# A change to a kernel

A Trainium2 kernel in Tile. Each change is traced through the code before it is run; then its result is given, and at the end why.

## The inputs

From the reference program:

~~~python
D_MODEL = 1024
BATCH = 1
SEQ = 2048
DEPTH = 1
N_Q_HEADS = 16
N_KV_HEADS = 2
HEAD_DIM = 64
Q_GROUP = N_Q_HEADS // N_KV_HEADS
ATTN_WIDTH = N_Q_HEADS * HEAD_DIM
KV_WIDTH = N_KV_HEADS * HEAD_DIM
WINDOW = 128
BLOCK = 128
NEG_INF = -1e30
NUM_BUCKETS = 32
MAX_DISTANCE = 128
POOL_WINDOWS = (2, 4, 8, 16)
N_POOL_GROUPS = 4
POOL_WIDTH = D_MODEL
POOL_GROUP_WIDTH = POOL_WIDTH // N_POOL_GROUPS
DEEPNORM_ALPHA = (2 * DEPTH) ** 0.25
DEEPNORM_BETA = (8 * DEPTH) ** -0.25
LN_EPS = 1e-5
SPLITS = (ATTN_WIDTH, KV_WIDTH, KV_WIDTH, ATTN_WIDTH, POOL_WIDTH, POOL_WIDTH, D_MODEL, D_MODEL)
IN_WIDTH = sum(SPLITS)
kernel_name = "hybrid_swa_sink_pool_deepnorm_adaln"
_drawn_inputs = setup_inputs
def setup_inputs(seed: int = 0) -> dict:
    key = jax.random.key(seed)
    ks = jax.random.split(key, 16)
    f32 = jnp.float32
    n = lambda k, shape: jax.random.normal(k, shape, f32)
    return {
        "x": n(ks[0], (BATCH, SEQ, D_MODEL)),
        "c": n(ks[1], (BATCH, D_MODEL)),
        "rel_bias": 0.5 * n(ks[2], (NUM_BUCKETS, N_Q_HEADS)),
        "w_ada": 0.1 * D_MODEL ** -0.5 * n(ks[3], (DEPTH, D_MODEL, 3 * D_MODEL)),
        "b_ada": 0.01 * n(ks[4], (DEPTH, 3 * D_MODEL)),
        "w_in": D_MODEL ** -0.5 * n(ks[5], (DEPTH, D_MODEL, IN_WIDTH)),
        "sinks": n(ks[6], (DEPTH, N_Q_HEADS)),
        "w_pool_mix": POOL_GROUP_WIDTH ** -0.5 * n(ks[7], (DEPTH, N_POOL_GROUPS, POOL_GROUP_WIDTH, POOL_GROUP_WIDTH)),
        "pool_scale": 1.0 + 0.1 * n(ks[8], (DEPTH, POOL_WIDTH)),
        "w_attn_proj": DEEPNORM_BETA * ATTN_WIDTH ** -0.5 * n(ks[9], (DEPTH, ATTN_WIDTH, D_MODEL)),
        "w_pool_proj": DEEPNORM_BETA * POOL_WIDTH ** -0.5 * n(ks[10], (DEPTH, POOL_WIDTH, D_MODEL)),
        "w_out": DEEPNORM_BETA * D_MODEL ** -0.5 * n(ks[11], (DEPTH, D_MODEL, D_MODEL)),
        "ln_gain": 1.0 + 0.02 * n(ks[12], (DEPTH, D_MODEL)),
        "ln_bias": 0.02 * n(ks[13], (DEPTH, D_MODEL)),
    }
def setup_inputs(seed=0):
    import zlib
    import numpy as np
    out = dict(_drawn_inputs(seed))
    spreads = {}
    factors = {'c': 4.439,
     'rel_bias': 8.0,
     'w_ada': 4.447,
     'b_ada': 8.0,
     'sinks': 8.0,
     'pool_scale': 7.063,
     'w_attn_proj': 3.191,
     'ln_gain': 2.89,
     'ln_bias': 2.747}
    for name, (base, spread) in spreads.items():
        noise = np.random.default_rng([zlib.crc32(name.encode()), seed]).standard_normal(out[name].shape)
        drawn = base * np.exp(spread * noise) if base else spread * noise
        out[name] = __import__('jax').numpy.asarray(drawn.astype(out[name].dtype))
    for name, factor in factors.items():
        out[name] = (out[name] * factor).astype(out[name].dtype)
    return out
~~~

## The kernel

This version passes the check below. Parts that the changes do not touch are left out, as marked.

~~~python
import math
from contextlib import ExitStack
import numpy as np
import concourse.bass as bass
import concourse.tile as tile
from concourse import mybir
from concourse.masks import make_identity
from concourse._compat import with_exitstack
F32 = mybir.dt.float32
F32R = mybir.dt.float32r
AF = mybir.ActivationFunctionType
ALU = mybir.AluOpType
PSUM = bass.MemoryType.PSUM
DRAM = bass.MemoryType.DRAM
P = 128
D = 1024
S = 2048
KT = D // P
CH = 512
NCH = S // CH
NB = CH // P
HEADS = 16
HD = 64
# ... lines 24 to 47 left out
def kernel_body(
# ... lines 49 to 55 left out
    wadat: bass.AP,
    wada: bass.AP,
# ... lines 58 to 61 left out
    mix: bass.AP,
    pscale: bass.AP,
    wap: bass.AP,
    wpp: bass.AP,
    wout: bass.AP,
    gain: bass.AP,
    lnb: bass.AP,
    out: bass.AP,
):
    nc = tc.nc
    pe, act, dve, pool, sp = (Ordered(tc, e) for e in (nc.tensor, nc.scalar, nc.vector, nc.gpsimd, nc.sync))
    dp = ctx.enter_context(tc.tile_pool(name="dp", bufs=1, space=DRAM))
    cp = ctx.enter_context(tc.tile_pool(name="cp", bufs=1))
    ps = ctx.enter_context(tc.tile_pool(name="ps", bufs=1, space=PSUM))
# ... lines 76 to 82 stand in the diff
    psc = cp.tile([P, KT], F32, name="psc")
    carry = cp.tile([P, KT, 16], F32, name="carry")
    fix = cp.tile([P, 4, 16], F32, name="fix")
    mhalf = cp.tile([P, 1], F32, name="mhalf")
    warm = cp.tile([P, 1], F32, name="warm")
    wmix_d = dp.tile([KT, P, 2, KT, P], F32, name="wmix_d")
    e_d = dp.tile([HEADS, ET], F32, name="e_d")
    e_rep = dp.tile([P, HEADS, ET], F32, name="e_rep")
    gate_d = dp.tile([KT, P], F32, name="gate_d")
    set_names = ("B11", "T1", "T2", "B21", "T3", "B22", "T4", "B12")
    def set_store(name):
        return {n: dp.tile([2, P, 2, CH], F32, name=f"{name}_{n}") for n in set_names}
    def split_store(name):
        return {n: dp.tile([4, P, 2, CH], F32, name=f"{name}_{n}_split") for n in set_names}
    b12_d = dp.tile([2, P, 2, CH], F32, name="b12_d")
# ... lines 98 to 102 left out
    gates_d = {n: dp.tile([2, KT, 2, P, CH], F32, name=f"{n}_d") for n in ("ag", "pg", "ma", "mp")}
    y_d = dp.tile([S // P, P, KT, P], F32, name="y_d")
    def as32(ap):
        return ap.bitcast(F32)
    def low(engine, dst, src, hi):
        engine.tensor_tensor(dst, src, as32(hi), ALU.subtract)
    def mm(*args, **kw):
        pe.matmul(*args, **kw)
    def mm3(acc, whi, wlo, uhi, ulo, start, stop, **kw):
        mm(acc, whi, uhi, start=start, stop=False, **kw)
        mm(acc, whi, ulo, start=False, stop=False, **kw)
        mm(acc, wlo, uhi, start=False, stop=stop, **kw)
    def bank(tag="mm"):
        return ps.tile([P, CH], F32, tag=tag, bufs={"mm": 4, "lg": 2, "pt": 1, "pv": 1}[tag], name=tag)
    class Pools:
        def __init__(self, name, **bufs):
            self.name, self.bufs = name, bufs
        def __enter__(self):
            self.stack = ExitStack()
            self.t = self.stack.enter_context(tc.tile_pool(name=self.name, bufs=1, reuse_waits="tile"))
# ... lines 123 to 125 left out
        def weights(self):
            return wp.tile([P, 3, CH], F32, tag="W", bufs=2, name="W")
        def last(self, own):
            return (self.t if own else wp).tile([P, CH], F32, tag="A22", bufs=2, name="A22")
        def split(self):
            return wp.tile([P, D], F32R, tag="wset", bufs=4, name="w_set")
        def spare(self, dt=F32):
            return self.t.tile([P, D], dt, tag="spare", bufs=self.bufs["spare"], name="spare")
        def c(self, name="c", dt=F32, tag="c"):
            return self.t.tile([P, CH], dt, tag=tag, bufs=self.bufs[tag], name=name)
        def p(self, name):
            return self.c(name, tag="p")
    def split_set(name, i, src, n=1, eng=None):
        a, d = eng or (nc.scalar, nc.vector)
        t = sets[name]
        dst = t[:, i : i + n]
        hi, lo = dst[:, :, 0, :], dst[:, :, 1, :]
# ... lines 143 to 146 left out
    def build(ph, name, half, src):
        r = ph.spare()
        nc.sync.dma_start(r, src[half].rearrange("p a b -> p (a b)"))
        split_set(name, 2 * half, r.rearrange("p (a b) -> p a b", a=2), 2)
    def fill_set(name, half, src, eng=None):
        dst = as32(sets[name][:, 2 * half : 2 * half + 2])
        (eng or nc.sync).dma_start(dst, src[2 * half : 2 * half + 2].rearrange("i p h c -> p i h c"))
    def put(store, name, i, src):
        sp.dma_start(store[name][i // 2, :, i % 2, :], src)
    def kept_parts(ph, dst, src):
# ... lines 157 to 161 left out
        def keep():
            for h in range(2):
                sp.dma_start(dst[:, h, :], as32(t[h]))
        return split, keep
    def sums_to(ph, store, i, load, work, b12):
# ... lines 167 to 169 left out
        def fetch():
            b.extend((ph.spare(), ph.spare()))
            for r in range(2):
                load(b[r], r)
        def sub(out, a, c):
            return lambda: pool.tensor_tensor(x(*out), x(*a), x(*c), ALU.subtract)
        todo = [(0, fetch), (3, lambda: work(b[0], 0)), (3.5, lambda: work(b[1], 1))]
        todo += [(at, sub(*z)) for at, z in (
# ... lines 178 to 182 left out
        for at, name, z in (
            (4, "B11", (0, 0)), (4.7, "B12", (0, 1)), (5.4, "B21", (1, 0)), (6.1, "B22", (1, 1)),
            (8.5, "T1", (0, 1)), (10, "T2", (1, 1)), (11.5, "T4", (1, 0)), (13, "T3", (0, 0)),
        ):
            if b12 or name != "B12":
                split, keep = kept_parts(ph, store[name][i], lambda z=z: x(*z))
                todo += [(at, split), (at + 1, keep)]
        return sorted(todo, key=lambda t: t[0])
    def resplit(ph, name, half):
        r = []
        def fetch():
            r.append(ph.spare())
            sp.dma_start(r[0], ain_d[0][name][half].rearrange("p a b -> p (a b)"))
        todo = [(0, fetch)]
        for j in range(2):
            split, keep = kept_parts(ph, ain0_d[name][2 * half + j], lambda j=j: r[0][:, j * CH : (j + 1) * CH])
            todo += [(3 + j, split), (4 + j, keep)]
        return todo
    class Quad:
        def __init__(self, srcs, consume):
            self.srcs, self.consume = srcs, consume
        def load(self, ph, own, q=nc.sync, e=nc.gpsimd):
            self.w, self.a22 = ph.weights(), ph.last(own)
            x = self.w
# ... lines 207 to 221 stand in the diff
            return self.w[:, 0:2]
        def third(self):
            return self.w[:, 0:3:2]
    def halves(hi, lo):
        return [(hi[:, x * CH : (x + 1) * CH], lo[:, x * CH : (x + 1) * CH]) for x in range(2)]
    def by_two(t):
        return t.rearrange("p (a c) -> p a c", a=2)
    def pair_split(ph, raw, a=nc.scalar, d=nc.vector):
        hi, lo = ph.split(), ph.split()
        a.copy(by_two(hi), raw)
        low(d, by_two(lo), raw, by_two(hi))
        return halves(hi, lo)
    def half_split(ph, raw):
        s = ph.split()
# ... lines 236 to 239 left out
    def product(acc, w, name, first=False, i0=0, i1=4):
        t = sets[name]
        hi, lo = w
        for i in range(i0, i1):
            cols = slice(i * P, (i + 1) * P)
            mm3(
                acc,
                hi[:, cols],
                lo[:, cols],
                t[:, i, 0, :],
                t[:, i, 1, :],
                first and i == 0,
# ... lines 252 to 254 left out
    def front(ph, q, tick):
        w = pair_split(ph, q.first())
        q.mid()
        a, b = bank(), bank()
        product(a, w[0], "B11", True)
        tick()
        product(b, w[1], "T1", True)
        tick()
        return a, b, None, None
    def back(ph, grp, opened, nxt, own, tick):
        st = []
        for q, (a, b, c, w) in zip(grp, opened):
# ... lines 267 to 269 left out
            if w is None:
                w = pair_split(ph, q.second())
                q.late()
            if c is None:
                c = bank("lg")
                product(c, w[1], "T2", True)
            tick()
            nc.vector.tensor_tensor(u2, c, u2, ALU.add)
            nc.gpsimd.tensor_tensor(p5, p5, u2, ALU.add)
            product(a, w[0], "B21")
            tick()
            q.consume(ph, 0, 0, a)
            st.append((q, b, c, u2, p5))
        for x, (q, b, c, u2, p5) in enumerate(st):
            w = pair_split(ph, q.third())
            if x < len(nxt):
                nxt[x].load(ph, own)
            product(c, w[1], "T3", True)
            tick()
            nc.vector.tensor_tensor(p5, c, p5, ALU.add)
            q.consume(ph, 1, 1, p5)
            product(b, w[0], "B22")
            tick()
            c12 = ph.c("c12")
            nc.vector.tensor_tensor(c12, b, u2, ALU.add)
            q.consume(ph, 0, 1, c12)
        for q in nxt[len(st) :]:
            q.load(ph, own)
        for q, b, c, u2, p5 in st:
            w = half_split(ph, q.a22)
            product(c, w, "T4")
            tick()
            nc.vector.tensor_tensor(u2, c, u2, ALU.add)
            q.consume(ph, 1, 0, u2)
    now, due = [0], []
    def defer(ticks, f):
        due.append((now[0] + ticks, len(due), f))
# ... lines 307 to 311 left out
    def ring(ph, groups, opened, hooks, nxt, after):
        pos = [0, 0]
        def tick():
            for f in hooks.get((pos[0], pos[1]), ()):
                f()
            for f in hooks.get((pos[0] - len(groups), pos[1]), ()):
# ... lines 318 to 321 left out
        for gi, grp in enumerate(groups):
            pos[:] = [gi, 0]
            own = gi % 2 == 0 and gi + 1 < len(groups)
            back(ph, grp, opened, (groups + [nxt])[gi + 1], own, tick)
            if gi + 1 < len(groups):
                opened = [front(ph, q, tick) for q in groups[gi + 1]]
# ... lines 328 to 331 left out
    def steps(hooks, groups, start, todo):
        sizes = [5 * len(g) + 2 * len(n) for g, n in zip(groups, groups[1:] + [[]])]
        for offset, f in todo:
            gi, at = 0, int(start + offset)
            while at >= sizes[gi]:
                at -= sizes[gi]
                gi += 1
            hooks.setdefault((gi, at), []).append(f)
    PLAN = (
        (0, "B11", 0), (1, "B11", 1), (2, "T1", 0), (4, "T1", 1), (5, "T2", 0), (6, "T2", 1), (8, "B21", 0),
        (9, "B21", 1), (11, "T3", 0), (12, "T3", 1), (14, "B22", 0), (15, "B22", 1), (17, "T4", 0), (18, "T4", 1),
# ... lines 343 to 348 left out
    def planned(hooks, ph, store, last):
        for p, name, half in PLAN:
            if (p < 14) != last:
                continue
            key = (-1, p) if last else (0, p - 14)
            hooks.setdefault(key, []).append(lambda name=name, half=half: set_half(ph, name, half, store))
        return hooks
    def kv_quad(s):
        vts = []
        def consume(ph, mi, t, src):
            if mi == 0:
                take_k(s, t, src)
            else:
                vt = ph.c("vt")
                nc.scalar.copy(vt, src)
                vts.append((t, vt))
        def turn(i):
            if s > 0 and i == 0:
                nc.vector.tensor_copy(vv[:, 0], vv[:, 2 * NB])
            turn_v(*vts[i])
        return Quad((win[TK], win[TV]), consume), turn
    def gate_quad(s, name, base, m, kind):
        def consume(ph, mi, t, src):
            g = ph.c("sig")
            nc.scalar.activation(g, src, AF.Sigmoid)
            if kind == "silu":
                nc.vector.tensor_tensor(g, g, src, ALU.mult)
            elif kind == "scaled":
                nc.vector.scalar_tensor_tensor(g, src, psc[:, m + mi : m + mi + 1], g, ALU.mult, ALU.mult)
            defer(2, lambda: sp.dma_start(gates_d[name][s, m + mi, t], g))
        return Quad((win[base + m], win[base + m + 1]), consume)
    def wide(ph, i):
        return ph.t.tile([P, D], F32, tag=f"wide{i}", bufs=1, name=f"wide{i}")
    def attn_quad(s, m):
        def consume(ph, mi, t, src):
# ... lines 384 to 388 left out
            nc.vector.tensor_tensor(ta[k][:, t * CH : (t + 1) * CH], src, g, ALU.mult)
        return Quad((wap[m], wap[m + 1]), consume)
    def pool_quad(s, m):
        def consume(ph, mi, t, src):
            g = ph.c("gp")
            nc.sync.dma_start(g, gates_d["mp"][s, m + mi, t])
            nc.vector.tensor_tensor(g, src, g, ALU.mult)
            dst = ta[m + mi][:, t * CH : (t + 1) * CH]
            nc.gpsimd.tensor_tensor(dst, g, dst, ALU.add)
            k = 8 * s + 4 * t
            nc.gpsimd.dma_start(
                y_d[k : k + 4, :, m + mi, :].rearrange("s p q -> p s q"), dst.rearrange("p (s q) -> p s q", s=4)
# ... lines 401 to 403 left out
    def load_z(ph, row):
        if row < S // P:
            zs[row] = [wide(ph, 2 + row % 6), 0]
            sp.dma_start(zs[row][0], xr[row * P : (row + 1) * P, :])
    def norm_row(ph, row, z):
        def small(name):
            return ph.t.tile([P, 1], F32, tag=name, bufs=2, name=name)
        total, mean, down, rs = (small(x) for x in ("total", "mean", "down", "rs"))
        def sums():
            act.activation(z, z, AF.Copy, accum_out=total)
        def squares():
            dve.tensor_scalar(mean, total, 1.0 / D, None, ALU.mult)
            dve.tensor_scalar(down, total, -1.0 / D, None, ALU.mult)
            act.activation(ph.spare(), z, AF.Square, bias=down, accum_out=rs)
        def power():
            dve.tensor_scalar(rs, rs, 1.0 / D, EPS, ALU.mult, ALU.add)
            pool.tensor_tensor(rs, rs, mhalf, ALU.pow)
            dve.scalar_tensor_tensor(z, z, mean, vec["gain"], ALU.subtract, ALU.mult)
        def scale():
            dve.scalar_tensor_tensor(z, z, rs, vec["lnb"], ALU.mult, ALU.add)
# ... lines 424 to 426 left out
        for at, f in ((1, sums), (2, squares), (3, power), (4, scale), (5, store)):
# ... lines 428 to 437 left out
    def turn_v(t, vt):
# ... lines 439 to 441 left out
        dst = vv[:, 1 + NB * t : 1 + NB * (t + 1)]
# ... lines 443 to 445 left out
    def take_k(s, t, kp):
# ... lines 447 to 449 left out
        for kv in range(2):
            src = kp[kv * HD : kv * HD + HD, :]
            for half in (kv, 1 - kv):
                dst = kk[half * HD : half * HD + HD, kv, :, c0 : c0 + CH]
# ... lines 454 to 474 left out
    def projection(us):
        acc = bank()
        def part(w, k0, k1):
            hi, lo = w
            for k in range(k0, k1):
                u = us[k // 4][:, k % 4]
                cols = slice(k * P, (k + 1) * P)
# ... lines 482 to 496 left out
    def attention(ph, s, q0, nxt):
# ... lines 498 to 546 left out
        def pool_diff(m, cur, acc):
            pl = cur[:, 16:]
# ... lines 549 to 554 left out
        def finish(kind, store, m, t, src, gate):
# ... lines 556 to 569 left out
            b11, t1, b21 = kept[kind, 0, 0], kept[kind, 0, 1], kept[kind, 1, 0]
# ... lines 571 to 576 left out
        def score_mms(j, b, q, qs):
            k0 = P if s == 0 and b == 0 else 0
            lg = bank("lg").rearrange("p (h k) -> p h k", h=2)
            for h in range(2):
                for hl in range(2):
                    mm(
                        lg[:, h, k0:],
                        qs[:, h, q * P : (q + 1) * P],
                        kk[:, j // 4, hl, b * P + k0 : (b + 2) * P],
# ... lines 586 to 588 left out
            return lg, k0
        def turn_mms(L, k0):
            pt = ps.tile([P, 2, 2, P], F32, tag="pt", bufs=1, name="pt")
            for hf in range(k0 // P, 2):
                for h in range(2):
                    pe.transpose(pt[:, hf, h, :], L[:, h, hf * P : (hf + 1) * P], ident)
            return pt
        def value_mms(j, b, k0, pth, ptl):
            pv = bank("pv")[:, 0 : 2 * P].rearrange("p (h q) -> p h q", h=2)
            todo = [(hf, x) for hf in range(k0 // P, 2) for x in (pth, ptl)]
            for n, (hf, x) in enumerate(todo):
                mm(pv, vv[:, b + hf, j // 4, :], x[:, hf], start=n == 0, stop=n == len(todo) - 1)
            return pv
        slots = []
        for j in range(KT):
            slots += [("mix", j, 0), ("mix", j, 1)]
            if j + 1 < KT:
                slots += [("q", j + 1, 0), ("q", j + 1, 1)]
        N = KT * 2 * NB
        U = 2 * NB
        def stage(kind, half, t):
            return tp.tile([P, CH], F32, tag=f"{kind}{half}{t}", bufs=1, name=f"{kind}{half}{t}")
# ... lines 611 to 613 left out
        tiles = {0: fetch(*slots[0][:2])}
        parts, accs, sums = {}, {}, {}
        lgs, exps, Ls, pvs, outs, ags, pgs = {}, {}, {}, {}, {}, {}, {}
        opened = []
# ... lines 618 to 620 left out
        def early_hi(x, which):
            hi, lo = ph.split(), ph.split()
            pre[x, which] = hi, lo
            act.copy(by_two(hi), nxt_group[x].first())
        def early_lo(x, which):
            hi, lo = pre[x, which]
            low(dve, by_two(lo), nxt_group[x].first(), by_two(hi))
            if which:
                nxt_group[x].late()
        def pair(x, which):
            return halves(*pre[x, which])
        def fill_one(n):
            x = (n - 60) // 2 if n < 64 else (n - 64) // 2
            if n < 64:
                if n % 2 == 0:
                    opened.append([bank(), bank(), None, None])
                k = (n - 60) % 3 == 0
                product(opened[x][k], pair(x, 0)[k], "T1" if k else "B11", True)
            elif n % 2 == 0 and x < 2:
                opened[x][2:] = [bank("lg"), pair(x, 1)]
                product(opened[x][2], pair(x, 1)[1], "T2", True)
        for n in range(N + 5):
            j, t, b = n // U, n // NB % 2, n % NB
            if n < N:
                lgs[n] = score_mms(j, n % U, b, qs[j, t])
            pt = None
            if n - 2 in Ls:
                L, k0 = Ls.pop(n - 2)
                pt = turn_mms(L, k0)
# ... lines 650 to 652 left out
            if n - 3 in pvs:
                pv = pvs.pop(n - 3)
                jj, tt, bb = (n - 3) // U, (n - 3) // NB % 2, (n - 3) % NB
                if bb == 0:
                    outs[jj, tt] = tp.tile([P, CH], F32, tag="o", bufs=2, name="o")
                if bb == 1:
                    ags[jj, tt] = ld("ag", gates_d["ag"][s, jj, tt])
                o2 = tp.tile([HD, 2, P], F32, tag="o2", bufs=2, name="o2")
                act.copy(o2, pv[HD:])
                for h in range(2):
                    dve.tensor_tensor(
                        outs[jj, tt][h * HD : (h + 1) * HD, bb * P : (bb + 1) * P], pv[0:HD, h, :], o2[:, h, :], ALU.add
# ... lines 665 to 668 left out
            if pt is not None:
                h0 = k0 // P
                pth = tp.tile([P, 2, 2, P], F32R, tag="pth", bufs=2, name="pth")
                ptl = tp.tile([P, 2, 2, P], F32R, tag="ptl", bufs=2, name="ptl")
                act.copy(pth[:, h0:], pt[:, h0:])
            if n < N:
                lg, c0 = lgs.pop(n)
                L = tp.tile([P, 2, 260], F32, tag="L", bufs=3, name="L")
                nm = tp.tile([P, 2], F32, tag="nm", bufs=4, name="nm")
                sm = tp.tile([P, 2], F32, tag="sm", bufs=4, name="sm")
                act.copy(L[:, :, 256], nsink[:, 2 * j : 2 * j + 2])
                for h in range(2):
                    dve.tensor_tensor_reduce(
                        L[:, h, c0:256],
                        lg[:, h, c0:],
# ... lines 684 to 686 left out
                        ALU.add,
# ... lines 688 to 699 left out
            if pt is not None:
                low(dve, ptl[:, h0:], pt[:, h0:], pth[:, h0:])
            if n - 1 in exps:
                E, e0, sm = exps.pop(n - 1)
                dve.tensor_scalar(E[:, 1, e0:256], E[:, 1, e0:256], sm[:, 1:2], None, ALU.mult)
                Ls[n - 1] = (E, e0)
            i = n // 2
            if i < len(slots):
                kind, m, st = slots[i]
                if n % 2 == 0:
                    accs[kind, m, st], parts[i] = projection(us[st])
                parts[i](tiles[i // 2][1:], 4 * (n % 2), 4 * (n % 2) + 4)
            elif n >= 60:
                fill_one(n)
            if pt is not None:
# ... lines 715 to 718 left out
            if w in tiles and tiles[w][0] is not None:
# ... lines 720 to 724 left out
            if n % U == 2 and j + 1 < KT:
                bts[j + 1] = bias_tile(j + 1)
            for st in range(2):
                if n % U == 6 + 2 * st - (U if st else 0) and (m := j + 1 - st) < KT and ("q", m, st) in accs:
# ... lines 729 to 732 left out
            for at, x, which in ((57, 0, 0), (60, 1, 0), (62, 0, 1), (64, 1, 1)):
                if n == at:
                    early_hi(x, which)
                if n == at + 1:
                    early_lo(x, which)
            if n in (59, 62):
                nxt_group[n // 62].mid()
            for st in range(2):
                if n % U == 3 + 2 * st and (j, st) in sums:
                    pgs[j, st] = ld("pg", gates_d["pg"][s, j, st])
                if n % U == ((4, 6 + (j + 1 < KT))[st]) and (j, st) in sums:
                    pl = pool_diff(j, sums.pop((j, st)), accs.pop(("mix", j, st)))
                    finish("p", pin_d[s], j, st, pl, pgs.pop((j, st)))
            for st in range(2):
                if n % U == 2 + 2 * st and ("mix", j, st) in accs:
                    sums[j, st] = pool_sums(j, st, accs["mix", j, st])
            for x in [x for x in outs if n == x[0] * U + x[1] * NB + NB + 2]:
                finish("a", ain_d[s], *x, outs.pop(x), ags.pop(x))
            if n in (26, 42):
                fill_set("T1", n // 42, nxt_store["T1"], sp)
            for start, name in ((57, "B11"), (58, "B21"), (59, "T2"), (61, "B22")):
                if n == start:
                    for half in range(2):
                        fill_set(name, half, nxt_store[name], sp)
            if n == 51:
                for q in nxt_group:
                    q.load(ph, False)
        for what in puts:
            put(*what)
        return opened
    make_identity(nc, ident)
    nc.vector.memset(mhalf, -0.5)
    nc.vector.memset(carry, 0.0)
    for g, w in enumerate(POOL_W):
        nc.vector.memset(fix[:, g, :], 1.0)
        for i in range(w - 1):
            nc.vector.memset(fix[:, g, i : i + 1], w / (i + 1.0))
    nc.scalar.activation(warm, mhalf, AF.Sigmoid)
    def fold_parts(ph, g):
        m, r, w = [], [], []
        def fetch(half):
            if half == 0:
                r.append(ph.c("mr"))
                sp.dma_start(r[0], mix[g])
            r.append(ph.spare())
            sp.dma_start(r[-1], wpt[g, half])
        def split(half):
            if half == 0:
                for n in ("mhi", "mlo"):
                    m.append(ph.t.tile([P, CH], F32R, tag="A22", bufs=2, name=n))
                act.copy(m[0], r[0])
                low(dve, m[1], r[0], m[0])
            w[:] = ph.split(), ph.split()
            act.copy(w[0], r[-1])
            low(dve, w[1], r[-1], w[0])
        def fold(half):
            mhi, mlo = m
            hi, lo = w
            for i in range(0, 4, 2):
                acc = bank("pt" if i else "pv").rearrange("p (e c) -> p e c", e=2)
                for e in range(2):
                    for ct in range(2):
                        a0 = ct * CH + (i + e) * P
                        cols = slice(ct * 256, (ct + 1) * 256)
                        mm3(acc[:, e], hi[:, a0 : a0 + P], lo[:, a0 : a0 + P], mhi[:, cols], mlo[:, cols], ct == 0, ct == 1)
                src = acc.rearrange("p e (m d) -> p e m d", m=2)
                st = [ph.c(n, F32R).rearrange("p (m e d) -> p m e d", m=2, e=2) for n in ("st_hi", "st_lo")]
                by = [x.rearrange("p m e d -> p e m d") for x in st]
                nc.scalar.copy(by[0], src)
                low(nc.vector, by[1], src, by[0])
                k = 4 * half + i
                for hl in range(2):
                    dst = wmix_d[2 * g : 2 * g + 2, :, hl, k : k + 2, :].rearrange("m p k d -> p m k d")
                    nc.gpsimd.dma_start(dst, as32(st[hl]))
        return (
            (0, lambda: fetch(0)),
            (1, lambda: split(0)),
            (2, lambda: (fold(0), fetch(1))),
            (3, lambda: split(1)),
            (4, lambda: fold(1)),
        )
    def modulate(u, k):
        dve.tensor_scalar(u, u, mod[:, 8 + k : 9 + k], mod[:, k : k + 1], ALU.mult, ALU.add)
    def gate_quads(s):
        kv, turn = kv_quad(s)
        quads = [kv]
        for name, base, kind in (("ag", TAG, "silu"), ("pg", TPG, "scaled"), ("ma", TMA, ""), ("mp", TMP, "")):
            for m in range(0, KT, 2):
                quads.append(gate_quad(s, name, base, m, kind))
        groups = [quads[i : i + 2] for i in range(0, 14, 2)] + [quads[14:15], quads[15:17]]
        return groups, turn
    def cols(t, n):
        return t[:, n * CH : (n + 1) * CH]
    def gate_modulation(ph, m, cb):
        wa = []
        def fetch():
            wa.append(ph.spare())
            sp.dma_start(wa[0], wada[m])
        def work():
            dve.tensor_tensor_reduce(
# ... lines 833 to 846 stand in the diff
        act.dma_start(psc, pscale)
        act.dma_start(nsink, sinks.partition_broadcast(P))
        act.activation(sg, ct, AF.Sigmoid)
# ... lines 850 to 970 stand in the diff
            at(3 + j // 2, 3 + 5 * (j % 2), lambda j=j: spread_bias(j))
        for i in range(4):
            ks = (i, 4 + i)
            todo = sums_to(
                ph,
                u1_d,
                i,
                lambda x, r, ks=ks: sp.dma_start(x, xt[1, ks[r]]),
# ... lines 979 to 988 stand in the diff
        return ring(ph, groups, opened, hooks, [], lambda tick: first_q(ph, tick))
    def second_phase(ph, opened, groups, turn):
        hooks = {(1, 1 + 2 * i): [lambda i=i: turn(i)] for i in range(2)}
        for p, name, half in ((0, "T3", 0), (1, "T3", 1), (3, "T4", 0), (5, "T4", 1)):
            hooks.setdefault((0, p), []).append(lambda name=name, half=half: fill_set(name, half, u1_d[name]))
        cb = ph.t.tile([P, D], F32, tag="cb", bufs=1, name="cb")
        def gate_rows():
            nc.scalar.dma_start(gate_d.rearrange("k p -> p k"), mod[:, 16:24], allow_slow_non_contiguous=True)
            nc.scalar.dma_start(cb, gate_d.rearrange("k p -> (k p)").partition_broadcast(P))
        hooks[(0, 2)] = [gate_rows]
        def load_wo(x, k):
            for n in range(2):
                sp.dma_start(cols(x, n), wout[k, n])
        halves_of = [(name, half) for name in set_names[:-1] for half in range(2)]
        for i in range(4):
            ks = (i, 4 + i)
            todo = sums_to(
                ph,
                wo_d,
                i,
                lambda x, r, ks=ks: load_wo(x, ks[r]),
                lambda x, r: dve.tensor_tensor(x, x, cb, ALU.mult),
                False,
            )
            steps(hooks, groups, 5 + 26.5 * i, todo)
            for n in range(4):
                if halves_of:
                    steps(hooks, groups, 19 + 26.5 * i + 2.6 * n, resplit(ph, *halves_of.pop(0)))
        for half in range(2):
            hooks.setdefault((-1, 3 + half), []).append(lambda half=half: fill_set("T2", half, u1_d["B12"]))
        return ring(ph, groups, opened, hooks, [], lambda tick: first_q(ph, tick))
    def pairs(make):
# ... lines 1021 to 1036 stand in the diff
    with Pools("a0") as ph:
        gates1 = gate_quads(1)
        opened = attention(ph, 0, q0, (u1_d, gates1[0][0]))
    with Pools("g1", spare=2, p=4, c=5) as ph:
        late_sets(ph.t, "T4", "T3")
        q0 = second_phase(ph, opened, *gates1)
    with Pools("a1") as ph:
        attn0 = pairs(lambda m: attn_quad(0, m))
        opened = attention(ph, 1, q0, (ain0_d, attn0[0]))
    kv_stack.close()
    ta, vec = {}, {}
    with Pools("mix", spare=2, p=4, c=5) as ph:
        late_sets(ph.t, "T3", "T4")
        for k in range(4, KT):
            ta[k] = wide(ph, k)
        phases = []
        for s in range(2):
            phases.append((pairs(lambda m, s=s: attn_quad(s, m)) if s else attn0, ain_d[s]))
            phases.append((pairs(lambda m, s=s: pool_quad(s, m)), pin_d[s]))
        outs = [out_quad(k) for k in range(0, S // P, 2)]
        phases.append(([outs[i : i + 2] for i in range(0, 8, 2)], wo_d))
        for i, (groups, store) in enumerate(phases):
            hooks = {}
            if i == 0:
                for p, name, half in ((0, "T3", 0), (1, "T3", 1), (3, "T4", 0), (5, "T4", 1)):
                    hooks.setdefault((0, p), []).append(lambda name=name, half=half: fill_set(name, half, ain0_d[name]))
            else:
                planned(hooks, ph, store, False)
            after, nxt = None, []
            if i + 1 < len(phases):
                planned(hooks, ph, phases[i + 1][1], True)
# ... lines 1068 to 1077 left out
            opened = ring(ph, groups, opened, hooks, nxt, after)
_INS = ['xt', 'xr', 'c', 'ccol', 'relT', 'wadat', 'wada', 'bada', 'win', 'wpt', 'sinks', 'mix', 'pscale', 'wap', 'wpp', 'wout', 'gain', 'lnb']
_OUT = (S, D)
def kernel(**inputs):
    import concourse.bacc as _bacc
    import concourse.tile as _tile
    from concourse.bass_utils import run_bass_kernel_spmd as _run
    a = {k: np.asarray(v) for k, v in inputs.items()}
    x = a["x"][0]
    wi = a["w_in"][0]
    def m_tiles(w, order=range(KT)):
        return w.reshape(KT, P, -1, P)[list(order)].transpose(2, 1, 0, 3).reshape(-1, P, D)
    by_halves = (0, 2, 4, 6, 1, 3, 5, 7)
    pin = 2 * D + 2 * P
    laid = {
        "xt": x.reshape(2, 2, CH, KT, P).transpose(0, 3, 4, 1, 2).reshape(2, KT, P, 2 * CH),
        "xr": x,
# ... lines 1095 to 1101 stand in the diff
        "wpt": wi[:, pin : pin + D].T.reshape(4, 2, P, 2, CH).transpose(0, 3, 2, 1, 4).reshape(4, 2, P, D),
        "sinks": a["sinks"][0],
        "mix": a["w_pool_mix"][0].reshape(4, 2, P, 256).transpose(0, 2, 1, 3).reshape(4, P, 512),
        "pscale": a["pool_scale"][0].reshape(KT, P).T,
        "wap": m_tiles(a["w_attn_proj"][0], by_halves),
        "wpp": m_tiles(a["w_pool_proj"][0], by_halves),
        "wout": a["w_out"][0].reshape(KT, P, 2, CH).transpose(0, 2, 1, 3),
        "gain": a["ln_gain"][0],
        "lnb": a["ln_bias"][0],
    }
    nc = _bacc.Bacc("TRN2", target_bir_lowering=False, num_devices=1)
    arrays, args = {}, []
    for name in _INS:
        v = np.ascontiguousarray(laid[name])
        arrays[f"in_{name}_dram"] = v
        args.append(nc.dram_tensor(f"in_{name}_dram", v.shape, mybir.dt.from_np(v.dtype), kind="ExternalInput").ap())
    args.append(nc.dram_tensor("out_0_dram", _OUT, F32, kind="ExternalOutput").ap())
# ... lines 1119 to 1121 left out
    return r.results[0]["out_0_dram"].reshape(1, S, D)
~~~

## The check

Each version is built for the chip and then run in the instruction-level simulator with its race detector on. The run must end, and the outputs must be finite and agree with the reference within bounds. A version can fail by a data race, a semaphore race, a deadlock, NaN or inf, wrong values, a read of memory that it has not written, or a refusal by the build. The simulator fills memory that was never written with NaN and refuses most reads of bytes that still belong to an earlier tile. Tile gives a tile its slot at its first write; tiles of one tag take their slots in the order in which the code first writes them, while other ready work may be reordered; a deadlock over slots is found when the kernel is built. The race detector takes semaphore waits and drains, with what follows from them, as order. Queue order serves between TensorE's matmuls and transposes, except in the row-tile case below; on another engine it does not order a compute instruction's write after an earlier compute instruction's read, whatever the distance. It also counts as data races, when nothing orders them, two engines on one PSUM bank and 32-partition quadrant, reads included; two matmuls from different row tiles of one tiling mode into one bank and quadrant; and two Pool instructions in which different Q7 cores both read or both write the same 16 partitions, the cores being counted from each operand's start partition. A wait on an engine's compute instruction covers its earlier compute instructions. Most reads of SBUF or PSUM bytes last written under another tensor's name are refused, padding included.

## Change 1, to the kernel above

~~~diff
--- before.py
+++ after.py
@@ -76,7 +76,7 @@
     wp = ctx.enter_context(tc.tile_pool(name="wp", bufs=1))
     def set_tile(pl, n):
         return pl.tile([P, 4, 2, CH], F32R, tag=f"set_{n}", name=f"set_{n}")
-    sets = {n: set_tile(cp, n) for n in ("B11", "T1", "T2", "B21", "B22")}
+    sets = {n: set_tile(cp, n) for n in ("B11", "T1", "T2", "B21")}
     ident = cp.tile([P, P], F32, name="ident")
     mod = cp.tile([P, 24], F32, name="mod")
     nsink = cp.tile([P, HEADS], F32, name="nsink")
@@ -207,15 +207,18 @@
             q.dma_start(x[:, 2, :], self.srcs[1][:, 0:CH])
             q.dma_start(self.a22, self.srcs[1][:, CH:])
             q.dma_start(x[:, 0, :], self.srcs[0][:, 0:CH])
-            e.tensor_tensor(x[:, 1, :], x[:, 2, :], self.a22, ALU.add)
+            if e is not None:
+                self.sum1(e)
+        def sum1(self, e):
+            e.tensor_tensor(self.w[:, 1, :], self.w[:, 2, :], self.a22, ALU.add)
         def mid(self, q=nc.gpsimd, e=nc.gpsimd):
             x = self.w
             e.tensor_tensor(x[:, 1, :], x[:, 1, :], x[:, 0, :], ALU.subtract)
             e.tensor_tensor(x[:, 2, :], x[:, 0, :], x[:, 2, :], ALU.subtract)
             q.dma_start(x[:, 0, :], self.srcs[0][:, CH:])
-        def late(self):
+        def late(self, e=nc.gpsimd):
             x = self.w
-            nc.gpsimd.tensor_tensor(x[:, 0, :], x[:, 0, :], x[:, 1, :], ALU.subtract)
+            e.tensor_tensor(x[:, 0, :], x[:, 0, :], x[:, 1, :], ALU.subtract)
         def first(self):
             return self.w[:, 0:2]
         def second(self):
@@ -833,14 +836,17 @@
                 wa[0], wa[0], cb, 1.0, mod[:, m : m + 1], ALU.mult, ALU.add, mod[:, m : m + 1]
             )
         return (0, fetch), (3, work)
-    def head(ph, places):
+    def head(ph):
         ct = ph.t.tile([P, KT], F32, tag="ct", bufs=1, name="ct")
         sg = ph.t.tile([P, KT], F32, tag="sg", bufs=1, name="sg")
         cb = ph.t.tile([P, D], F32, tag="cb", bufs=1, name="cb")
-        count = [0]
-        def place():
-            count[0] += 1
-            return places[(count[0] - 1) % len(places)]
+        big = kvp.tile([P, 4 * (P + 2 * CH)], F32, tag="kk", name="head_kk")
+        small = kvp.tile([P, 2 * (2 * NB + 1) * P], F32, tag="vv", name="head_vv")
+        early = [pl.tile([P, 4 * D], F32, tag=f"set_{n}", name=f"head_{n}") for n, pl in (("B22", cp), ("T3", ph.t), ("T4", ph.t))]
+        places = [t[:, i * D : (i + 1) * D] for t in (*early, big) for i in range(4)]
+        ws = [places[2 * k : 2 * k + 2] for k in range(KT)]
+        late = [small[:, i * D : (i + 1) * D] for i in range(2)]
+        by_pe = KT + 6
         sp.dma_start(ct, ccol)
         sp.dma_start(cb, c.partition_broadcast(P))
         act.dma_start(mod, bada)
@@ -850,121 +856,123 @@
         dve.tensor_tensor(ct, ct, sg, ALU.mult)
         dve.tensor_scalar(mod[:, KT:], mod[:, KT:], 1.0, None, ALU.add)
         dve.tensor_scalar(nsink, nsink, -1.0, None, ALU.mult)
-        cg = [t for t in (places[5][:, 0:CH], places[5][:, CH:])]
-        for h in range(2):
-            act.activation(cg[h], cols(cb, h), AF.Sigmoid)
-            dve.tensor_tensor(cols(cb, h), cols(cb, h), cg[h], ALU.mult)
-        ws, xs, ts = {}, {}, {}
-        by_pe = (0, 4, 1, 5, 2, 6)
-        def load_w(k):
-            ws[k] = place(), place()
-            sp.dma_start(ws[k][0], (wadat if k in by_pe else wada)[k])
-            sp.dma_start(ws[k][1], wada[KT + k])
-        def load_x(k):
-            if k in (0, 1, 6):
-                t = ph.spare()
+        act.activation(late[0], cb, AF.Sigmoid)
+        dve.tensor_tensor(cb, cb, late[0], ALU.mult)
+        xs, ts, sums, starts = {}, {}, {}, []
+        def load(k):
+            for w, m in zip(ws[k], (k, KT + k)):
+                sp.dma_start(w, (wadat if m < by_pe else wada)[m])
+            if k in (0, 1, 6, 7):
+                t = ph.spare() if k < 2 else late[k - 6]
                 xs[k] = cols(t, 0), cols(t, 1)
                 sp.dma_start(t, xt[0, k])
                 return
-            xs[k] = [ph.p("x") if k in (4, 5, 7) else ph.c("x") for h in range(2)]
+            if k < 4:
+                xs[k] = [ph.c("x") for h in range(2)]
+            else:
+                xs[k] = [big[:, 4 * D :] if k == 5 else ph.c("x"), ph.last(True)]
             for h, x in enumerate(xs[k]):
                 sp.dma_start(x, cols(xt[0, k], h))
-        sums = {}
         def pe_modulation(k):
-            if k not in by_pe:
-                return
-            sums[k] = bank(("pv", "pt", "lg", "lg")[by_pe.index(k) % 4])
-            for i in range(KT):
-                mm(sums[k][:, 0:1], ws[k][0][:, i * P : (i + 1) * P], ct[:, i : i + 1], start=i == 0, stop=i == KT - 1)
+            sums[k] = bank(("pv", "pt", "lg", "lg")[k % 4])
+            for n, m in enumerate((k, KT + k)):
+                if m < by_pe:
+                    for i in range(KT):
+                        mm(
+                            sums[k][:, n : n + 1],
+                            ws[k][n][:, i * P : (i + 1) * P],
+                            ct[:, i : i + 1],
+                            start=i == 0,
+                            stop=i == KT - 1,
+                        )
         def modulation(k):
-            for m, wa in ((KT + k, ws[k][1]), (k, ws[k][0])):
-                if m in by_pe:
-                    dve.tensor_tensor(mod[:, k : k + 1], mod[:, k : k + 1], sums[k][:, 0:1], ALU.add)
-                else:
-                    dve.tensor_tensor_reduce(
-                        wa, wa, cb, 1.0, mod[:, m : m + 1], ALU.mult, ALU.add, mod[:, m : m + 1]
-                    )
             m = KT + k
+            if m < by_pe:
+                both = mod.rearrange("p (a k) -> p a k", a=3)[:, 0:2, k]
+                dve.tensor_tensor(both, both, sums[k][:, 0:2], ALU.add)
+            else:
+                w = ws[k][1]
+                dve.tensor_tensor_reduce(w, w, cb, 1.0, mod[:, m : m + 1], ALU.mult, ALU.add, mod[:, m : m + 1])
+                dve.tensor_tensor(mod[:, k : k + 1], mod[:, k : k + 1], sums[k][:, 0:1], ALU.add)
             for x in xs[k]:
                 act.activation(x, x, AF.Identity, bias=mod[:, k : k + 1], scale=mod[:, m : m + 1])
         def minus(dst, a, b):
-            pool.tensor_tensor(dst, a, b, ALU.subtract)
+            dve.tensor_tensor(dst, a, b, ALU.subtract)
         def parts(name, i, src):
             split_set(name, i, src, eng=(act, dve))
+        def upper(i):
+            pe_modulation(i)
+            modulation(i)
+            b11, b12 = xs[i]
+            t = ts[i] = ph.p("t")
+            parts("B11", i, b11)
+            minus(t, b12, b11)
+            pool.dma_start(b12_d[i // 2, :, i % 2, :], b12)
+            parts("T1", i, t)
+        def lower(i):
+            pe_modulation(4 + i)
+            modulation(4 + i)
+            b21, b22 = xs[4 + i]
+            parts("B21", i, b21)
+            minus(ts[i], b22, ts[i])
+            parts("T2", i, ts[i])
         def rest_sums(i):
-            b11, b12 = xs[i]
-            b21, t = xs[4 + i][0], ts[i]
-            pool.dma_start(b12_d[i // 2, :, i % 2, :], b12)
-            minus(b11, t, b11)
-            minus(b21, b21, t)
-        def rest_parts(i):
-            parts("B22", i, xs[4 + i][1])
-            parts("T3", i, xs[i][0])
-            parts("T4", i, xs[4 + i][0])
+            minus(xs[i][0], ts[i], xs[i][0])
+            minus(xs[4 + i][0], xs[4 + i][0], ts[i])
         groups, turn = gate_quads(0)
         grp = groups[0]
-        starts = []
-        opened = [(bank(), bank(), None, None) for q in grp]
+        opened = [[bank(), bank(), None, None] for q in grp]
         def products(i):
             for w, (a, b, _, _) in zip(starts, opened):
                 product(a, w[0], "B11", True, i, i + 1)
                 product(b, w[1], "T1", True, i, i + 1)
-        load_w(0)
-        load_x(0)
-        load_w(4)
-        load_x(4)
+        for k in range(KT):
+            load(k)
+            if k < 2:
+                grp[k].load(ph, False, sp, None)
+        upper(0)
+        upper(1)
         for q in grp:
-            q.load(ph, False, sp, pool)
-        load_w(1)
-        load_x(1)
-        pe_modulation(0)
-        pe_modulation(4)
-        modulation(0)
-        load_w(5)
-        load_x(5)
-        for i in range(4):
-            t = ts[i] = ph.last(True)
-            minus(t, xs[i][1], xs[i][0])
-            parts("B11", i, xs[i][0])
-            if i > 0:
-                rest_sums(i - 1)
-            modulation(4 + i)
-            if i == 0:
-                load_w(2)
-                load_x(2)
-            if i == 1:
-                load_w(3)
-                load_x(3)
-            parts("T1", i, t)
-            minus(t, xs[4 + i][1], t)
-            if i < 3:
-                pe_modulation(i + 1)
-                pe_modulation(i + 5)
-            parts("B21", i, xs[4 + i][0])
-            if i == 0:
-                for q in grp:
-                    starts.append(pair_split(ph, q.first(), act, dve))
-            if i in (1, 2):
-                grp[i - 1].mid(pool, pool)
-            products(i)
-            if i < 3:
-                modulation(i + 1)
-            if i < 2:
-                load_w(6 + i)
-            parts("T2", i, t)
-            if i > 0:
-                rest_parts(i - 1)
-            if i == 1:
-                load_x(6)
-                load_x(7)
+            q.sum1(dve)
+            starts.append(pair_split(ph, q.first(), act, dve))
+        upper(2)
+        products(0)
+        for q in grp:
+            q.mid(pool, pool)
+        upper(3)
+        products(1)
+        lower(0)
+        products(2)
+        lower(1)
+        products(3)
+        rest_sums(0)
+        lower(2)
+        rest_sums(1)
+        for x, q in enumerate(grp):
+            if x:
+                lower(3)
+            opened[x][3] = pair_split(ph, q.second(), act, dve)
+            q.late(pool)
         rest_sums(3)
-        return groups, turn, opened, cb, lambda: rest_parts(3)
+        rest_sums(2)
+        late_sets(cp, "B22")
+        late_sets(ph.t, "T3", "T4")
+        parts("T4", 1, xs[5][0])
+        rest = [
+            lambda name=name, src=src, ks=ks: [parts(name, i, src(i)) for i in ks]
+            for name, src, ks in (
+                ("T3", lambda i: xs[i][0], range(4)),
+                ("B22", lambda i: xs[4 + i][1], range(4)),
+                ("T4", lambda i: xs[4 + i][0], (0, 2, 3)),
+            )
+        ]
+        return groups, turn, opened, cb, rest
     def first_phase(ph, groups, turn, opened, cb, rest):
         hooks = {}
         def at(group, pos, f):
             hooks.setdefault((group, pos), []).append(f)
         for g in range(4):
-            steps(hooks, groups, 28 * g, fold_parts(ph, g))
+            steps(hooks, groups, 28 * g + 6, fold_parts(ph, g))
         for i in range(2):
             at(1, 1 + 2 * i, lambda i=i: turn(i))
         for j in range(KT):
@@ -979,10 +987,11 @@
                 lambda x, r, ks=ks: modulate(x, ks[r]),
                 True,
             )
-            steps(hooks, groups, 28 * i + 5, todo)
+            steps(hooks, groups, 28 * i + 11, todo)
         for i in range(8):
-            steps(hooks, groups, 28 * (i // 2) + 21 + i % 2, gate_modulation(ph, 2 * KT + i, cb))
-        at(0, 1, rest)
+            steps(hooks, groups, 28 * (i // 2) + 26 + i % 2, gate_modulation(ph, 2 * KT + i, cb))
+        for n, f in zip((1, 2, 4), rest):
+            at(0, n, f)
         at(0, 3, lambda: bias_rows(ph))
         for half in range(2):
             at(-1, 3 + half, lambda half=half: build(ph, "T2", half, b12_d))
@@ -1021,16 +1030,11 @@
         return [[make(m), make(m + 2)] for m in (0, 4)]
     kv_stack = ExitStack()
     kvp = kv_stack.enter_context(tc.tile_pool(name="kvp", bufs=1))
-    def places():
-        big = kvp.tile([P, 4 * (P + 2 * CH)], F32, tag="kk", name="head_kk")
-        small = kvp.tile([P, 2 * (2 * NB + 1) * P], F32, tag="vv", name="head_vv")
-        return [t[:, i * D : (i + 1) * D] for t, n in ((big, 4), (small, 2)) for i in range(n)]
     def late_sets(pl, *names):
         for n in names:
             sets[n] = set_tile(pl, n)
     with Pools("g0", spare=2, p=4, c=5) as ph:
-        late_sets(ph.t, "T4", "T3")
-        started = head(ph, places())
+        started = head(ph)
         kk = kvp.tile([P, 2, 2, P + 2 * CH], F32R, tag="kk", name="kk")
         vv = kvp.tile([P, 2 * NB + 1, 2, P], F32R, tag="vv", name="vv")
         q0 = first_phase(ph, *started)
@@ -1095,7 +1099,7 @@
         "c": a["c"][0],
         "ccol": a["c"][0].reshape(KT, P).T,
         "relT": a["rel_bias"].T,
-        "wadat": m_tiles(a["w_ada"][0][:, : 8 * P]),
+        "wadat": m_tiles(a["w_ada"][0][:, : 14 * P]),
         "wada": a["w_ada"][0].T.reshape(24, P, D),
         "bada": a["b_ada"][0].reshape(24, P).T,
         "win": np.concatenate([m_tiles(wi[:, :pin]), m_tiles(wi[:, pin + D :])]),
~~~

### Trace

1. The diff, hunk by hunk.
   - `sets` drops "B22" from the initial cp tiles.
   - `Quad.load` gets `e=None`, `sum1` and `late(e)`.
   - `head` builds scratch from tags set_B22 (cp), set_T3 and set_T4 (ph.t), kk and vv (kvp). It puts x on spare, c, A22 and head tiles, computes 14 modulation columns on PE in banks pv, pt and lg, reorders everything, and returns `rest` as three closures.
   - `first_phase` moves the folds from `28 * g` to `28 * g + 6`, the sums from +5 to +11, the gate rows from +21 to +26, and `rest` to (0,1), (0,2), (0,4).
   - `places()` and the early `late_sets` go. "wadat" grows to 14 tiles.

2. Do the scratch shapes fit? `early` tiles are 4*1024 = 4096 words, as is a set of 4*2*512. `big` has 4608 words: four places plus `big[:, 4 * D :]` of 512 = CH. `small` has 2304, and `late` takes 2048. `places` holds 16 slices, so ws[0..7] are all distinct. They fit.

3. Which `wada` rows does PE handle? `by_pe` = 14 gives m = 0..7 and 8..13, and wadat has 14 tiles. For k = 6 and 7, m = 14 and 15 load from `wada` and go to `tensor_tensor_reduce` with cb. Columns 0 of `sums[k]` are written for all k, and column 1 for k < 6. Does the start for column 1 harm column 0? It clears only written-bits in the bank; column 0's group has ended and its data stay. `both` picks mod[:, k] and mod[:, 8+k], matching sums columns 0 and 1.

4. Are c, p and A22 slots sufficient in `head`? Tag c (5): xs[2] two, xs[3] two, xs[4][0] one. Tag p (4): ts[0..3]. Tag A22 in ph.t (2): xs[4][1] and xs[5][1]. Spares (2): k = 0 and 1. Each count equals its limit, with none over it.

5. Could `late` collide with the sigmoid scratch? `late[0]` is read by the cb multiply before `load(6)` writes it; Tile orders the DMA after that read. The head_vv tile is last read by the "T4" closure at (0,4) for i = 2, 3, and vv is first written by `turn` at (1,1) in the printed lines. For kk, `parts("T4", 1, xs[5][0])` is the last read of `big`, and it precedes `take_k`. Both handovers follow code order.

6. Are the sets ready? Ticks in `back` of group 0: positions 0..3 in the first loop, 4 and 5 for quad 0 and 6 and 7 for quad 1 in the second, 8 and 9 for T4, then `front` 10..13. The count 5*2 + 2*2 = 14 agrees with `sizes`. T3 is written at 1 and first used before tick 4; B22 is written at 2 and used before tick 5; T4 is written at 4 and used before tick 8. All are in time. xs[4][1] and xs[5][1] are last read at (0,2), before the next quad's load.

7. wset in `head`: `starts` hold all four slots up to `products(3)`. The second splits come after that call, so their waits can be met.

8. Now the moved folds. `fold_parts` writes `ph.t.tile([P, CH], F32R, tag="A22", bufs=2, ...)` twice in `split(0)`. Who else holds this tag? `last(own)` uses `self.t`, the same pool and tag, when own is true. `own = gi % 2 == 0 and gi + 1 < len(groups)`, so group 0 loads group 1's quads there.
   Before: split at 1, last fold at 4. mhi and mlo took free slots before `nxt[0].load` ahead of tick 4; that DMA waited only for the fold at tick 4.
   After: `int(start + offset)` = 6, 7, 8, 9, 10. `nxt[0].load` is written before tick 4 and `nxt[1].load` before tick 6. At tick 7 both slots belong to group 1's a22 tiles.

9. When do those a22 tiles end? Their last reader is `w = half_split(ph, q.a22)` in `back` of group 1, at about position 8 of that group, some 15 ticks after the `act.copy(m[0], r[0])` that needs the slot. Could the scheduler run `half_split` early? It takes a wset tile. `split(0)` itself then takes two wset tiles, `w[:] = ph.split(), ph.split()`, whose writes follow m[0] in code, and m[0] and w[0] are both on the ordered `act`. Tiles of one tag are first written in code order, so the later `half_split` tile cannot precede w[0].

10. Does another route break the loop? `fold(0)` at tick 8 puts matmuls reading mhi on `pe`, as do all products (`mm` calls `pe.matmul`). Group 1's wset tiles are freed only by products behind that fold. So mhi waits for `half_split` of group 1, which waits for wset slots, which wait for mhi by way of the fold. The cycle closes. It does not depend on omitted lines 318 to 321: counting ticks from 0 or 1 leaves tick 7 after the first a22 writes, and mhi and mlo need both slots.

11. Do the later folds matter? g = 1 starts at 28, group 2, also even, with the same conflict. The other shifts (sums +11, gate rows +26) touch spare and mod, and nothing certain shows there.

12. Weighing: scratch aliasing, PSUM columns and set timing all close. The A22 cycle is present on every schedule and would be met while slots are assigned, before any simulation. The forecast is a deadlock found by the build.

Verdict before the run: it deadlocks (chance of passing: 7 in 100).

### Result

The version deadlocked.

~~~text
DeadlockException: Deadlock detected!
Tile A22_1091 (needed by I-1093, InstDMACopy from kernel.py::208) is waiting for a slot of tag 'A22' (without tag= or offset=, a tile's tag is its name) of pool 'wp' (bufs=2); all of that tag's slots are held by A22_215, A22_224.
Tile mhi_762 (needed by I-764, InstTensorCopy from kernel.py::46) is waiting for a slot of tag 'A22' of pool 'g0' (bufs=2); all of that tag's slots are held by A22_671, A22_725.
Tile W_1090 (needed by I-1092, InstDMACopy from kernel.py::207) is waiting for a slot of tag 'W' (without tag= or offset=, a tile's tag is its name) of pool 'wp' (bufs=2); all of that tag's slots are held by W_670, W_724.
Tile spare_929 (needed by I-931, InstDMACopy from kernel.py::46) is waiting for a slot of tag 'spare' (without tag= or offset=, a tile's tag is its name) of pool 'g0' (bufs=2); all of that tag's slots are held by spare_744, spare_828.
If the tiles on a line above must be live at the same time, raise bufs= for their tag or give some of them another tag.
  line 1123, in kernel: with _tile.TileContext(nc) as tc:
~~~

## Trying a fix

Steps 8 to 10 hold. The message's mhi_762, wanted at tick 7, waits for pool g0's A22 slots, held by group 1's a22 tiles A22_671 and A22_725; the other waits follow. The folds need ticks at which no prefetched a22 tile holds those slots, for every g.

~~~diff
--- before.py
+++ after.py
@@ -972,6 +972,6 @@
         def at(group, pos, f):
             hooks.setdefault((group, pos), []).append(f)
-        for g in range(4):
-            steps(hooks, groups, 28 * g + 6, fold_parts(ph, g))
+        for g, start in enumerate((28, 56, 84, 110)):
+            steps(hooks, groups, start, fold_parts(ph, g))
         for i in range(2):
             at(1, 1 + 2 * i, lambda i=i: turn(i))
@@ -988,7 +988,7 @@
                 True,
             )
-            steps(hooks, groups, 28 * i + 11, todo)
+            steps(hooks, groups, 28 * i + 5, todo)
         for i in range(8):
-            steps(hooks, groups, 28 * (i // 2) + 26 + i % 2, gate_modulation(ph, 2 * KT + i, cb))
+            steps(hooks, groups, 28 * (i // 2) + 21 + i % 2, gate_modulation(ph, 2 * KT + i, cb))
         for n, f in zip((1, 2, 4), rest):
             at(0, n, f)
~~~

Folds at 28, 56 and 84 take A22 before the even group's loads; the fourth runs at group 8's positions 5 to 9, after group 7 released its tiles. The sizes sum to 115, so 114 fits. Sums at +5 and gate rows at +21 keep two spares enough and start after rest. The risks are the fourth fold beside the T2 builds and first_q, left-out lines, and a fault in the new head that the deadlock hid. Chance of passing: 72 in 100.

The patched version passed the check.

The run confirms that the patch cures the fault for the check; it was not run on a chip. All three edits ran together, so neither the need for +5 and +21 nor the count of `spare` tiles is proven separately. The patch gives up the change's three offsets and starts the four folds 22, 22, 22 and 20 ticks later than the change had them. The risks from left-out lines did not show.

## Why change 1 failed

The deciding rule is the stated one of Tile: tiles of one tag are first written in code order, so a tile that waits for a slot also holds back every later tile of its own tag. Here that tag is `wset`: the tiles of `half_split` are first written after `w[0]`, and `w[0]` stands on `act` behind the copy into `mhi`, which waits for the A22 slots. A hook on a shared tag therefore needs ticks at which enough slots are free or their holders can finish without the hook.

Before the change, the folds took their two slots at the start of groups 0, 2, 4 and 6, ahead of that group's loads.

On a chip. The build stops while the instructions are being ordered, so no program exists and nothing reaches a chip.

The trace in hindsight. The forecast of a deadlock was right, and step 8 decided it: `nxt[1].load` before tick 6 fills the second A22 slot, and `split(0)` comes at tick 7.

One false detail is in step 11: "g = 1 starts at 28, group 2". With `28 * g + 6` it starts at 34, position 6 of group 2; 28 is where that group begins. The conflict there stands.

Steps 9 and 10 lean on `Ordered` keeping `act` and `pe` in code order and on the body of `half_split`, both left out. The message fits that reading, since the `wp` tiles that group 0's `half_split` reads were still held. The scratch aliasing and PSUM columns of steps 2 to 7 are untouched by the repair, and the patched version passed the simulator.

To carry over. When a hook that takes slots of a shared tag is moved to a later tick, list who holds each slot of that tag in that pool at the new tick. Then check whether the holder's last reader needs another tag or an ordered engine queued behind the moved hook.
